# Placement of the token-major MoE tensors `n_tok` and `n_hi` in the two overlaid SBUF regions

A Trainium2 kernel in raw Bass, reviewed for correctness before it was run.

## The reference

~~~python
import jax, jax.numpy as jnp
from jax import lax
import numpy as np
D_MODEL = 1024
BATCH = 1
SEQ = 256
DEPTH = 2
CHUNK = 64
N_META = 16
D_MIX = D_MODEL
HEAD_DIM = 64
N_Q_HEADS = 8
N_KV_HEADS = 2
Q_PER_KV = N_Q_HEADS // N_KV_HEADS
D_ATTN = N_Q_HEADS * HEAD_DIM
D_KV = N_KV_HEADS * HEAD_DIM
WINDOW = 128
WINDOW_CHUNKS = WINDOW // CHUNK
POOL_SIZES = (2, 4, 8, 16)
N_POOL_GROUPS = len(POOL_SIZES)
D_POOL = D_MIX - D_ATTN
POOL_GROUP = D_POOL // N_POOL_GROUPS
D_IN_PROJ = D_ATTN + 2 * D_KV + D_POOL
D_FF = D_MODEL * 7 // 2
N_EXPERTS = 8
TOP_K = 2
N_DENSE = (DEPTH + 1) // 2
N_MOE = DEPTH // 2
EPS = 1e-5
NEG_INF = -1e30
kernel_name = "hymba_swa_sink_pool_moe_trunk"
def rmsnorm(x, g):
    x32 = x.astype(jnp.float32)
    y = x32 * lax.rsqrt(jnp.mean(x32 * x32, axis=-1, keepdims=True) + EPS)
    return (y * g.astype(jnp.float32)).astype(x.dtype)
def sink_softmax(s, sink):
    sink_b = jnp.broadcast_to(sink, s.shape[:-1] + (1,))
    p = jax.nn.softmax(jnp.concatenate([s, sink_b], axis=-1), axis=-1)
    return p[..., :-1]
def chunk_window_attention(q, k, v, sinks):
    b, l, _ = q.shape
    n_chunks = (l - N_META) // CHUNK
    q = q.reshape(b, l, N_KV_HEADS, Q_PER_KV, HEAD_DIM) * (HEAD_DIM ** -0.5)
    k = k.reshape(b, l, N_KV_HEADS, HEAD_DIM)
    v = v.reshape(b, l, N_KV_HEADS, HEAD_DIM)
    sink = sinks.astype(jnp.float32).reshape(N_KV_HEADS, Q_PER_KV)
    qm, km, vm = q[:, :N_META], k[:, :N_META], v[:, :N_META]
    s_meta = jnp.einsum('bqhgd,bkhd->bhgqk', qm, km).astype(jnp.float32)
    p_meta = sink_softmax(s_meta, sink[None, :, :, None, None])
    o_meta = jnp.einsum('bhgqk,bkhd->bqhgd', p_meta.astype(v.dtype), vm)
    o_meta = o_meta.reshape(b, N_META, D_ATTN)
    def to_chunks(t):
        t = jnp.pad(t[:, N_META:], ((0, 0), (WINDOW_CHUNKS * CHUNK, 0), (0, 0), (0, 0)))
        return t.reshape(b, n_chunks + WINDOW_CHUNKS, CHUNK, N_KV_HEADS, HEAD_DIM)
    def banded(t, t_meta):
        tc = to_chunks(t)
        meta_b = jnp.broadcast_to(t_meta[:, None], (b, n_chunks, N_META, N_KV_HEADS, HEAD_DIM))
        bands = [tc[:, i:i + n_chunks] for i in range(WINDOW_CHUNKS + 1)]
        return jnp.concatenate([meta_b] + bands, axis=2)
    kb = banded(k, km)
    vb = banded(v, vm)
    chunk_idx = jnp.arange(n_chunks)[:, None]
    valid = jnp.concatenate(
        [jnp.ones((n_chunks, N_META), dtype=bool)]
        + [jnp.broadcast_to(chunk_idx >= WINDOW_CHUNKS - i, (n_chunks, CHUNK))
           for i in range(WINDOW_CHUNKS + 1)], axis=1)
    qf = q[:, N_META:].reshape(b, n_chunks, CHUNK, N_KV_HEADS, Q_PER_KV, HEAD_DIM)
    s = jnp.einsum('bnqhgd,bnkhd->bnhgqk', qf, kb).astype(jnp.float32)
    s = jnp.where(valid[None, :, None, None, None, :], s, NEG_INF)
    p = sink_softmax(s, sink[None, None, :, :, None, None])
    o = jnp.einsum('bnhgqk,bnkhd->bnqhgd', p.astype(v.dtype), vb)
    o = o.reshape(b, n_chunks * CHUNK, D_ATTN)
    return jnp.concatenate([o_meta, o], axis=1)
def multiscale_pool(u, w_pool, scale):
    b, l, _ = u.shape
    u32 = u.astype(jnp.float32)
    cs = jnp.cumsum(u32, axis=1)
    outs = []
    for gi, w in enumerate(POOL_SIZES):
        sl = slice(gi * POOL_GROUP, (gi + 1) * POOL_GROUP)
        c = cs[..., sl]
        c_lag = jnp.pad(c, ((0, 0), (w, 0), (0, 0)))[:, :l]
        count = jnp.minimum(jnp.arange(1, l + 1), w).astype(jnp.float32)[None, :, None]
        outs.append((c - c_lag) / count - u32[..., sl])
    d = jnp.stack(outs, axis=2).astype(u.dtype)
    y = jnp.einsum('blgc,gcd->blgd', d, w_pool).reshape(b, l, D_POOL)
    return y * scale
def swiglu(x, w_gate, w_up, w_down):
    return (jax.nn.silu(x @ w_gate) * (x @ w_up)) @ w_down
def moe_swiglu(x, w_router, w_gate, w_up, w_down):
    logits = (x @ w_router).astype(jnp.float32)
    top_vals, top_idx = lax.top_k(logits, TOP_K)
    gates = jax.nn.softmax(top_vals, axis=-1)
    gate_full = jnp.sum(jax.nn.one_hot(top_idx, N_EXPERTS, dtype=jnp.float32) * gates[..., None], axis=1)
    gate_full = gate_full.astype(x.dtype)
    y = jnp.zeros_like(x)
    for e in range(N_EXPERTS):
        y = y + gate_full[:, e:e + 1] * swiglu(x, w_gate[e], w_up[e], w_down[e])
    return y
def setup_inputs(seed: int = 0) -> dict:
    key = jax.random.key(seed)
    ks = jax.random.split(key, 20)
    f32 = jnp.float32
    def nrm(k, shape, scale):
        return jax.random.normal(k, shape, f32) * scale
    return {
        "x": nrm(ks[0], (BATCH, SEQ, D_MODEL), 1.0),
        "meta_tokens": nrm(ks[1], (N_META, D_MODEL), 1.0),
        "norm_mix_g": 1.0 + nrm(ks[2], (DEPTH, D_MODEL), 0.02),
        "w_in": nrm(ks[3], (DEPTH, D_MODEL, D_IN_PROJ), D_MODEL ** -0.5),
        "attn_sinks": nrm(ks[4], (DEPTH, N_Q_HEADS), 0.5),
        "pool_w": nrm(ks[5], (DEPTH, N_POOL_GROUPS, POOL_GROUP, POOL_GROUP), POOL_GROUP ** -0.5),
        "pool_scale": 1.0 + nrm(ks[6], (DEPTH, D_POOL), 0.02),
        "w_out": nrm(ks[7], (DEPTH, D_MIX, D_MODEL), D_MIX ** -0.5),
        "norm_ffn_g": 1.0 + nrm(ks[8], (DEPTH, D_MODEL), 0.02),
        "dense_w_gate": nrm(ks[9], (N_DENSE, D_MODEL, D_FF), D_MODEL ** -0.5),
        "dense_w_up": nrm(ks[10], (N_DENSE, D_MODEL, D_FF), D_MODEL ** -0.5),
        "dense_w_down": nrm(ks[11], (N_DENSE, D_FF, D_MODEL), D_FF ** -0.5),
        "moe_w_router": nrm(ks[12], (N_MOE, D_MODEL, N_EXPERTS), D_MODEL ** -0.5),
        "moe_w_gate": nrm(ks[13], (N_MOE, N_EXPERTS, D_MODEL, D_FF), D_MODEL ** -0.5),
        "moe_w_up": nrm(ks[14], (N_MOE, N_EXPERTS, D_MODEL, D_FF), D_MODEL ** -0.5),
        "moe_w_down": nrm(ks[15], (N_MOE, N_EXPERTS, D_FF, D_MODEL), D_FF ** -0.5),
        "final_norm_g": 1.0 + nrm(ks[16], (D_MODEL,), 0.02),
    }
def reference(x, meta_tokens, norm_mix_g, w_in, attn_sinks, pool_w, pool_scale, w_out,
              norm_ffn_g, dense_w_gate, dense_w_up, dense_w_down, moe_w_router,
              moe_w_gate, moe_w_up, moe_w_down, final_norm_g):
    b = x.shape[0]
    meta = jnp.broadcast_to(meta_tokens[None].astype(x.dtype), (b, N_META, D_MODEL))
    h = jnp.concatenate([meta, x], axis=1)
    for layer in range(DEPTH):
        xn = rmsnorm(h, norm_mix_g[layer])
        proj = xn @ w_in[layer]
        q = proj[..., :D_ATTN]
        k = proj[..., D_ATTN:D_ATTN + D_KV]
        v = proj[..., D_ATTN + D_KV:D_ATTN + 2 * D_KV]
        u = proj[..., D_ATTN + 2 * D_KV:]
        a = chunk_window_attention(q, k, v, attn_sinks[layer])
        p = multiscale_pool(u, pool_w[layer], pool_scale[layer])
        h = h + jnp.concatenate([a, p], axis=-1) @ w_out[layer]
        xn = rmsnorm(h, norm_ffn_g[layer])
        if layer % 2 == 0:
            i = layer // 2
            f = swiglu(xn, dense_w_gate[i], dense_w_up[i], dense_w_down[i])
        else:
            i = layer // 2
            f = moe_swiglu(xn.reshape(-1, D_MODEL), moe_w_router[i], moe_w_gate[i],
                           moe_w_up[i], moe_w_down[i]).reshape(h.shape)
        h = h + f
    return rmsnorm(h[:, N_META:], final_norm_g)
_drawn_inputs = setup_inputs
def setup_inputs(seed=0):
    import zlib
    import numpy as np
    out = dict(_drawn_inputs(seed))
    spreads = {}
    factors = {'attn_sinks': 4.841, 'final_norm_g': 2.86}
    for name, (base, spread) in spreads.items():
        noise = np.random.default_rng([zlib.crc32(name.encode()), seed]).standard_normal(out[name].shape)
        drawn = base * np.exp(spread * noise) if base else spread * noise
        out[name] = __import__('jax').numpy.asarray(drawn.astype(out[name].dtype))
    for name, factor in factors.items():
        out[name] = (out[name] * factor).astype(out[name].dtype)
    return out
~~~

## The kernel before

This version failed with a data race:

~~~text
RaceCondition: Single-core race (core 0)
WRITE(n_tok) without proper synchronization with prior op READ(mix_hi) which is PE instruction #3099, but this WRITE is only synchronized with PE instructions through #3097.
Prior Instruction I-4175 :  PE Matmult out=[dt.float32@bank_set+1024:[[4096, 128], [1, 512]]] in=[dt.float32r@w_lo_set+4096:[[6144, 128], [1, 512]], dt.float32r@mix_hi_set+1104:[[2176, 128], [1, 128]]] start_tensor_calc=False stop_tensor_calc=False tile_size=(128, 128) tile_position=(0, 0) 
Current Instruction I-5754 : ACT Activation wait:S[h_tok_ready]>=2 out=[dt.float32@n_tok_set+1024:[[2048, 128], [1, 512]], dt.float32@sums_set+1:[[4, 128], [1, 1]]] in=[dt.float32@h_tok_set+1024:[[2048, 128], [1, 512]], 0, 1, 0] func=ActivationFunctionType.Square  update:S[tok_sum_ready]++1
~~~

Parts that the change does not touch are left out, as marked.

~~~python
from contextlib import ExitStack
import concourse.bass as bass
from concourse import mybir
F32 = mybir.dt.float32
F32R = mybir.dt.float32r
I32 = mybir.dt.int32
U32 = mybir.dt.uint32
ALU = mybir.AluOpType
ACT = mybir.ActivationFunctionType
AXX = mybir.AxisListType.X
P = 128
D = 1024
KT = D // P
META, SEQ, CHUNK = 16, 256, 64
L = META + SEQ
NT = SEQ // P
HEADS, HD = 8, 64
POOL_GROUPS = 4
FF = 3584
STEPS = FF // 512
EXPERTS = 8
EPS = 1e-5
NEG = -1e30
GW = 2048
RAW = 7
SPLIT = 3
MIX_G = 9
FFN_G = 6 * STEPS
FFN0 = MIX_G
MIX1 = MIX_G + FFN_G
MOE = MIX1 + MIX_G
LOADS = 5
CONSTS = 20
WINDOW_STEPS = 12
GAP, CHOSEN, ROUTED = 5, 11, 17
GATED = 24
AHEAD = 2
def build(nc, x_t, gains, sinks, pool_w, pool_scale, final_g, w_router, w_mix, w_ffn, w_moe, out):
    with ExitStack() as ctx:
        def sb(name, shape, dt=F32):
            return ctx.enter_context(nc.sbuf_tensor(name, shape, dt))
        def sem(name):
            return ctx.enter_context(nc.semaphore(name))
        bank = ctx.enter_context(nc.psum_tensor("bank", [P, 8, 512], F32))
        raw = sb("raw", [P, RAW, GW])
        w_hi = sb("w_hi", [P, SPLIT, GW], F32R)
        w_lo = sb("w_lo", [P, SPLIT, GW], F32R)
        h_t = sb("h_t", [P, KT, L])
        gain = sb("gain", [P, 4, KT])
        sink = sb("sink", [P, 2 * HEADS])
        pw = sb("pw", [P, 2 * POOL_GROUPS, P])
        pscale = sb("pscale", [P, 2 * POOL_GROUPS])
        router = sb("router", [P, KT, EXPERTS])
        g_final = sb("g_final", [P, D])
        eps = sb("eps", [P, 1])
        ones = sb("ones", [P, P])
        ident = sb("ident", [P, P])
        before = sb("before", [P, P])
        slot_no = sb("slot_no", [P, P])
        expert_no = sb("expert_no", [P, NT, EXPERTS])
        mask = sb("mask", [P, NT, L])
        head_count = sb("head_count", [P, POOL_GROUPS, META])
        inv_count = sb("inv_count", [P, POOL_GROUPS, META])
        sums = sb("sums", [P, 2, NT])
        total = sb("total", [P, NT])
        rms = sb("rms", [P, 2])
        rstd2 = sb("rstd2", [P, 2])
        rstd = sb("rstd", [P, L])
        rms_t = sb("rms_t", [P, L])
        rms_v = sb("rms_v", [P, NT + 1])
        rstd_v = sb("rstd_v", [P, NT + 1])
        with ExitStack() as r1:
            sq, xn_hi, xn_lo = (r1.enter_context(nc.sbuf_tensor(n, [P, KT, L], t))
                                for n, t in (("sq", F32), ("xn_hi", F32R), ("xn_lo", F32R)))
        with ExitStack() as r1:
            h_tok, n_hi, n_lo = (r1.enter_context(nc.sbuf_tensor(n, [P, NT, D], t))
                                 for n, t in (("h_tok", F32), ("n_hi", F32R), ("n_lo", F32R)))
        sb("region1", [P, 3 * KT * L])
        with ExitStack() as r2:
            def r(name, shape, dt=F32):
                return r2.enter_context(nc.sbuf_tensor(name, shape, dt))
            mix_hi = r("mix_hi", [P, KT, L], F32R)
            mix_lo = r("mix_lo", [P, KT, L], F32R)
            u_pad = r("u_pad", [P, POOL_GROUPS, META + L])
            win_a = r("win_a", [P, POOL_GROUPS, META + L])
            win_b = r("win_b", [P, POOL_GROUPS, META + L])
            pooled = r("pooled", [P, POOL_GROUPS, L])
            q_t = r("q_t", [P, HEADS // 2, L])
            k_t = r("k_t", [P, L])
            v_tok = r("v_tok", [P, NT + 1, P])
            prob = r("prob", [P, 3, L])
            prob_t = r("prob_t", [P, 2, NT + 1, P])
            row_max = r("row_max", [P, 24])
            neg_max = r("neg_max", [P, 24])
            exp_sum = r("exp_sum", [P, 24])
            exp_sink = r("exp_sink", [P, 24])
            den = r("den", [P, 24])
            inv_den = r("inv_den", [P, 24])
        with ExitStack() as r2:
            ff_hi = r2.enter_context(nc.sbuf_tensor("ff_hi", [P, 4, 2, L], F32R))
            ff_lo = r2.enter_context(nc.sbuf_tensor("ff_lo", [P, 4, 2, L], F32R))
            ff_silu = r2.enter_context(nc.sbuf_tensor("ff_silu", [P, 2, L], F32))
            ff_h = r2.enter_context(nc.sbuf_tensor("ff_h", [P, 2, L], F32))
        with ExitStack() as r2:
            def r(name, shape, dt=F32):
                return r2.enter_context(nc.sbuf_tensor(name, shape, dt))
            n_tok = r("n_tok", [P, NT, D])
            xr = r("xr", [P, KT, SEQ])
            xg = r("xg", [P, KT, P])
            xg_hi = r("xg_hi", [P, KT, P], F32R)
            xg_lo = r("xg_lo", [P, KT, P], F32R)
            pick = r("pick", [P, NT, P], F32R)
            pick_t = r("pick_t", [P, NT * P], F32R)
            gate_col = r("gate_col", [P, NT])
            slot_gate = r("slot_gate", [P, 1])
            e_silu = r("e_silu", [P, 512])
            e_h = r("e_h", [P, 512])
            ht_hi = r("ht_hi", [P, 4, P], F32R)
            ht_lo = r("ht_lo", [P, 4, P], F32R)
            y = r("y", [P, 2, 512])
            y_hi = r("y_hi", [P, 2, 512], F32R)
            y_lo = r("y_lo", [P, 2, 512], F32R)
            lg, top, oh1, oh2, ga, gb, chosen, posa = (
                r(n, [P, NT, EXPERTS]) for n in
                ("lg", "top", "oh1", "oh2", "ga", "gb", "chosen", "posa"))
            top_at = r("top_at", [P, NT, EXPERTS], U32)
            top_no = r("top_no", [P, NT, 2])
            gap, e2, den2, g1, g2 = (r(n, [P, NT]) for n in ("gap", "e2", "den2", "g1", "g2"))
            gates = r("gates", [P, 2 * EXPERTS + 1, NT])
            place = r("place", [P, 2 * EXPERTS + 1, NT])
            most = r("most", [P, 1])
            rounds_f = r("rounds_f", [P, 1])
            rounds = r("rounds", [P, 1], I32)
        x_loaded = [sem("x_loaded0"), sem("x_loaded1")]
        consts_loaded = sem("consts_loaded")
        loaded = [sem(f"loaded{s}") for s in range(RAW)]
        consts_built = sem("consts_built")
        hi_ready = sem("hi_ready")
        lo_ready = sem("lo_ready")
        weights_done = sem("weights_done")
        squares_ready = sem("squares_ready")
        square_sum_ready = sem("square_sum_ready")
        rms_ready = sem("rms_ready")
        rstd_ready = sem("rstd_ready")
        square_part = sem("square_part")
        v_evicted = sem("v_evicted")
        gate_scaled = sem("gate_scaled")
        up_scaled = sem("up_scaled")
        total_ready = sem("total_ready")
        gain_loaded = sem("gain_loaded")
        xn_hi_ready = sem("xn_hi_ready")
        xn_lo_ready = sem("xn_lo_ready")
        proj_evicted = sem("proj_evicted")
        window_step = sem("window_step")
        inv_count_ready = sem("inv_count_ready")
        zeros_ready = sem("zeros_ready")
        pooled_ready = sem("pooled_ready")
        scores_ready = sem("scores_ready")
        masked_ready = sem("masked_ready")
        neg_max_ready = sem("neg_max_ready")
        exp_ready = sem("exp_ready")
        exp_sink_ready = sem("exp_sink_ready")
        den_ready = sem("den_ready")
        inv_den_ready = sem("inv_den_ready")
        prob_ready = sem("prob_ready")
        prob_t_psum = sem("prob_t_psum")
        prob_t_main = sem("prob_t_main")
        prob_t_meta = sem("prob_t_meta")
        head_out_ready = sem("head_out_ready")
        pool_out_ready = sem("pool_out_ready")
        mix_hi_ready = sem("mix_hi_ready")
        mix_lo_ready = sem("mix_lo_ready")
        out_added = sem("out_added")
        silu_ready = sem("silu_ready")
        ff_h_ready = sem("ff_h_ready")
        ff_hi_ready = sem("ff_hi_ready")
        ff_lo_ready = sem("ff_lo_ready")
        down_part = sem("down_part")
        down_added = sem("down_added")
        out_tok_psum = sem("out_tok_psum")
        h_tok_ready = sem("h_tok_ready")
        tok_sum_ready = sem("tok_sum_ready")
        tok_rms_ready = sem("tok_rms_ready")
        tok_rstd_ready = sem("tok_rstd_ready")
        n_tok_ready = sem("n_tok_ready")
        n_hi_ready = sem("n_hi_ready")
        n_lo_ready = sem("n_lo_ready")
        xr_psum = sem("xr_psum")
        xr_ready = sem("xr_ready")
        xr_late_ready = sem("xr_late_ready")
        logits_psum = sem("logits_psum")
        route_step = sem("route_step")
        gap_exp_ready = sem("gap_exp_ready")
        places_psum = sem("places_psum")
        pick_ready = sem("pick_ready")
        gate_col_ready = sem("gate_col_ready")
        slots_psum = sem("slots_psum")
        slots_ready = sem("slots_ready")
        gathered_psum = sem("gathered_psum")
        xg_ready = sem("xg_ready")
        xg_hi_ready = sem("xg_hi_ready")
        xg_lo_ready = sem("xg_lo_ready")
        e_silu_ready = sem("e_silu_ready")
        e_h_ready = sem("e_h_ready")
        ht_psum = sem("ht_psum")
        ht_hi_ready = sem("ht_hi_ready")
        ht_lo_ready = sem("ht_lo_ready")
        y_ready = sem("y_ready")
        y_hi_ready = sem("y_hi_ready")
        y_lo_ready = sem("y_lo_ready")
        scattered_psum = sem("scattered_psum")
        scatter_added = sem("scatter_added")
        out_ready = sem("out_ready")
        stored = sem("stored")
        NORM_GAIN = (0, 2, 1)
        def tile_cols(t):
            return slice(META + t * P, META + (t + 1) * P) if t < NT else slice(0, META)
        def key_blocks(t):
            blocks = [(NT, 0, META)]
            if t < NT:
                blocks += [(kt, META + kt * P, META + (kt + 1) * P) for kt in range(t + 1)]
            return blocks
        def units(l):
            return [(t, j, b) for t in range(NT + 1 - l) for j in range(HEADS // 2) for b in range(2)]
        UNIT0 = (0, len(units(0)))
        PAIR0 = (0, len(units(0)) // 2)
        MIXED0 = (0, len(units(0)) // 2 + POOL_GROUPS)
        def ffn_gate(n, s):
            return FFN0 + 2 * s + (0 if n == 0 else 4 + 6 * (n - 1))
        def e_gate(n):
            return 0 if n == 0 else 4 + 6 * (n - 1)
        def e_down(n):
            return 8 + 6 * n if n < STEPS - 1 else FFN_G - 2
        block = ctx.enter_context(nc.Block())
        @block.sync
        def _(sp):
            def load(g, src, i=None):
                if g >= RAW or i is not None:
                    sp.wait_ge(lo_ready, g - RAW + 1 + (0 if i is None else FFN_G * i))
                sp.dma_start(raw[:, g % RAW, :], src).then_inc(loaded[g % RAW], 16)
            sp.dma_start(gain[:], gains).then_inc(gain_loaded, 16)
            for b in range(2):
                sp.dma_start(h_t[:, 4 * b:4 * b + 4, :], x_t[:, 4 * b:4 * b + 4, :]).then_inc(x_loaded[b], 16)
            load(0, w_mix[0, 0])
            load(1, w_mix[0, 1])
            sp.dma_start(sink[:], sinks.partition_broadcast(P)).then_inc(consts_loaded, 16)
            load(2, w_mix[0, 2])
            sp.dma_start(pw[:], pool_w).then_inc(consts_loaded, 16)
            sp.dma_start(pscale[:], pool_scale).then_inc(consts_loaded, 16)
            sp.dma_start(router[:], w_router).then_inc(consts_loaded, 16)
            sp.dma_start(g_final[:], final_g.partition_broadcast(P)).then_inc(consts_loaded, 16)
            for g in range(3, MIX_G):
                load(g, w_mix[0, g])
            for g in range(FFN_G):
                load(FFN0 + g, w_ffn[g])
            for g in range(MIX_G):
                load(MIX1 + g, w_mix[1, g])
            for g in range(RAW):
                load(MOE + g, w_moe[0, g])
            sp.wait_ge(route_step, ROUTED)
            end = sp.value_load(rounds[0:1, 0:1], min_val=EXPERTS, max_val=2 * EXPERTS)
            with sp.Fori(0, end) as i:
                this = sp.snap(i % EXPERTS)
                for g in range(RAW, FFN_G):
                    load(MOE + g, w_moe[this, g], i)
                following = sp.snap((i + 1) % EXPERTS)
                with sp.If(i < end - 1):
                    for g in range(RAW):
                        load(MOE + FFN_G + g, w_moe[following, g], i)
                with sp.Else():
                    sp.nop()
                sp.nop()
            for t in range(NT):
                sp.wait_ge(out_ready, t + 1)
                sp.dma_start(out[t * P:(t + 1) * P, :], n_tok[:, t, :]).then_inc(stored, 16)
            sp.wait_ge(stored, 16 * NT)
        @block.gpsimd
        def _(pool):
            pool.memset(eps[:], EPS).then_inc(consts_built, 1)
            pool.memset(ones[:], 1.0).then_inc(consts_built, 1)
            pool.memset(ident[:], 0.0).then_inc(consts_built, 1)
            pool.memset(before[:], 1.0).then_inc(consts_built, 1)
            pool.memset(mask[:], 0.0).then_inc(consts_built, 1)
            pool.memset(u_pad[:, :, 0:META], 0.0).then_inc(consts_built, 1)
            pool.memset(win_a[:, :, 0:META], 0.0).then_inc(consts_built, 1)
            pool.memset(win_b[:, :, 0:META], 0.0).then_inc(consts_built, 1)
            pool.iota(slot_no[:], [[1, P]], base=0, channel_multiplier=0,
                      allow_small_or_imprecise_dtypes=True).then_inc(consts_built, 1)
            pool.iota(expert_no[:], [[0, NT], [1, EXPERTS]], base=0, channel_multiplier=0,
                      allow_small_or_imprecise_dtypes=True).then_inc(consts_built, 1)
            pool.iota(head_count[:], [[0, POOL_GROUPS], [1, META]], base=1, channel_multiplier=0,
                      allow_small_or_imprecise_dtypes=True).then_inc(consts_built, 1)
            pool.wait_ge(consts_built, 11)
            pool.affine_select(ident[:], ident[:], [[-1, P]], ALU.not_equal, 1.0, base=0,
                               channel_multiplier=1).then_inc(consts_built, 1)
            pool.affine_select(before[:], before[:], [[1, P]], ALU.is_gt, 0.0, base=0,
                               channel_multiplier=-1).then_inc(consts_built, 1)
            pool.wait_ge(consts_built, 13)
            pool.memset(mask[0:64, 0, META + CHUNK:META + 2 * CHUNK], NEG).then_inc(consts_built, 1)
            pool.wait_ge(consts_built, 14)
            pool.memset(mask[0:64, 1, META + 3 * CHUNK:L], NEG).then_inc(consts_built, 1)
            pool.wait_ge(consts_built, 15)
            pool.memset(mask[64:128, 1, META:META + CHUNK], NEG).then_inc(consts_built, 1)
            pool.wait_ge(consts_built, 16)
            for g in range(POOL_GROUPS):
                pool.tensor_scalar(head_count[:, g, :], head_count[:, g, :], float(2 << g), None,
                                   ALU.min).then_inc(consts_built, 1)
# ... lines 308 to 337 left out
        def _(pe):
# ... lines 339 to 501 left out
            for kp in range(4):
                pe.wait_ge(h_tok_ready, 2 if kp < 2 else 4)
                for k in range(2):
                    for t in range(NT):
                        m = pe.transpose(bank[:, 4 + kp, (NT * k + t) * P:(NT * k + t + 1) * P],
                                         h_tok[:, t, (2 * kp + k) * P:(2 * kp + k + 1) * P], ident[:])
                m.then_inc(xr_psum, 1)
            pe.wait_ge(xr_ready, 4)
# ... lines 510 to 524 left out
            def gather(r):
                pe.wait_ge(pick_ready, NT * r + NT)
                for b in range(2):
                    for k in range(4):
                        cols = slice((4 * b + k) * P, (4 * b + k + 1) * P)
                        for t in range(NT):
                            pe.matmul(bank[:, 5 + b, k * P:(k + 1) * P], n_hi[:, t, cols], pick[:, t, :],
                                      start=t == 0, stop=False)
                            m = pe.matmul(bank[:, 5 + b, k * P:(k + 1) * P], n_lo[:, t, cols],
                                          pick[:, t, :], start=False, stop=t == NT - 1)
                    m.then_inc(gathered_psum, 1)
# ... lines 536 to 612 left out
        def _(act):
# ... lines 614 to 730 left out
            def token_squares(n, t, source):
                act.activation(source, h_tok[:, t, 512 * n:512 * n + 512], ACT.Square,
                               accum_out=sums[:, n, t:t + 1]).then_inc(tok_sum_ready, 1)
            def token_rms(first):
# ... lines 735 to 740 left out
            for n in range(2):
                for t in range(NT):
                    act.wait_ge(h_tok_ready, NT * n + t + 1)
                    token_squares(n, t, n_tok[:, t, 512 * n:512 * n + 512])
            token_rms(0)
            for k in range(4):
                turned(k)
            act.wait_ge(tok_rstd_ready, 1)
            for t in range(NT):
                act.activation(n_tok[:, t, :], h_tok[:, t, :], ACT.Copy,
                               scale=rstd2[:, t:t + 1]).then_inc(n_tok_ready, 1)
                if t == 0:
                    act.wait_ge(n_tok_ready, 1)
                    act.activation(n_hi[:, 0, :], n_tok[:, 0, :], ACT.Copy).then_inc(n_hi_ready, 1)
            act.wait_ge(n_tok_ready, 2)
            act.activation(n_hi[:, 1, :], n_tok[:, 1, :], ACT.Copy).then_inc(n_hi_ready, 1)
            act.wait_ge(route_step, GAP)
            act.activation(e2[:], gap[:], ACT.Exp).then_inc(gap_exp_ready, 1)
# ... lines 759 to 808 left out
            for n in range(2):
                for t in range(NT):
                    act.wait_ge(scatter_added, 4 * end + NT * n + t + 2)
                    token_squares(n, t, n_tok[:, t, 512 * n:512 * n + 512])
            token_rms(1)
        @block.vector
        def _(dve):
# ... lines 816 to 994 left out
            for n in range(2):
                for t in range(NT):
                    dve.wait_ge(out_tok_psum, 2 * n + t + 1)
                    dve.tensor_copy(h_tok[:, t, 512 * n:512 * n + 512], bank[:, 2 * n + t, :]
                                    ).then_inc(h_tok_ready, 1)
            def token_rstd(first):
# ... lines 1001 to 1069 left out
            for t in range(NT):
                dve.wait_ge(n_hi_ready, t + 1)
                dve.tensor_tensor(n_lo[:, t, :], n_tok[:, t, :], n_hi[:, t, :].bitcast(F32),
                                  ALU.subtract).then_inc(n_lo_ready, 1)
            dve.wait_ge(gap_exp_ready, 1)
# ... lines 1075 to 1094 left out
            def add_round(r):
                dve.wait_ge(scatter_added, 4 * r + 5)
                for c in range(2):
                    for t in range(NT):
                        dve.wait_ge(scattered_psum, 4 * r + 2 * c + t + 5)
                        dve.tensor_tensor(h_tok[:, t, 512 * c:512 * c + 512], h_tok[:, t, 512 * c:512 * c + 512],
                                          bank[:, (5, 6, 7, 2)[2 * c + t], :], ALU.add).then_inc(scatter_added, 1)
            with dve.Fori(0, end) as i:
# ... lines 1103 to 1155 left out
            for t in range(NT):
                dve.scalar_tensor_tensor(n_tok[:, t, :], h_tok[:, t, :], rstd2[:, t:t + 1], g_final[:],
                                         ALU.mult, ALU.mult).then_inc(out_ready, 1)
def kernel(x, meta_tokens, norm_mix_g, w_in, attn_sinks, pool_w, pool_scale, w_out, norm_ffn_g,
# ... lines 1160 to 1221 left out
    args = [nc.dram_tensor(n, a.shape, mybir.dt.from_np(a.dtype), kind="ExternalInput").ap()
            for n, a in arrays.items()]
    out = nc.dram_tensor("out", (SEQ, D), F32, kind="ExternalOutput").ap()
# ... lines 1225 to 1228 left out
~~~

## The change

The kernel overlays several phases on two SBUF regions: norm tensors and the token-major residual share region 1, while mixer, dense FFN and MoE tensors share region 2. The token norm starts its squares as soon as each half of the last output projection lands in `h_tok`, and uses `n_tok` as scratch while PE still reads `mix_hi`. The change exchanges two equal-sized tensors. `n_tok` moves beside `h_tok` in region 1, whose old contents are finished by then, and `n_hi`, first written later, takes the old place of `n_tok` in region 2.

~~~diff
--- before.py
+++ after.py
@@ -72,10 +72,10 @@
         with ExitStack() as r1:
             sq, xn_hi, xn_lo = (r1.enter_context(nc.sbuf_tensor(n, [P, KT, L], t))
                                 for n, t in (("sq", F32), ("xn_hi", F32R), ("xn_lo", F32R)))
         with ExitStack() as r1:
-            h_tok, n_hi, n_lo = (r1.enter_context(nc.sbuf_tensor(n, [P, NT, D], t))
-                                 for n, t in (("h_tok", F32), ("n_hi", F32R), ("n_lo", F32R)))
+            h_tok, n_tok, n_lo = (r1.enter_context(nc.sbuf_tensor(n, [P, NT, D], t))
+                                  for n, t in (("h_tok", F32), ("n_tok", F32), ("n_lo", F32R)))
         sb("region1", [P, 3 * KT * L])
         with ExitStack() as r2:
             def r(name, shape, dt=F32):
                 return r2.enter_context(nc.sbuf_tensor(name, shape, dt))
@@ -103,9 +103,9 @@
             ff_h = r2.enter_context(nc.sbuf_tensor("ff_h", [P, 2, L], F32))
         with ExitStack() as r2:
             def r(name, shape, dt=F32):
                 return r2.enter_context(nc.sbuf_tensor(name, shape, dt))
-            n_tok = r("n_tok", [P, NT, D])
+            n_hi = r("n_hi", [P, NT, D], F32R)
             xr = r("xr", [P, KT, SEQ])
             xg = r("xg", [P, KT, P])
             xg_hi = r("xg_hi", [P, KT, P], F32R)
             xg_lo = r("xg_lo", [P, KT, P], F32R)
~~~

## The check

The check is the build for the chip, then a run in the instruction-level simulator with its race detector on. The run must end, and the outputs must be finite and agree with the reference within bounds. The ways it can end:

A. it passes
B. a data race: two accesses to the same memory (SBUF, PSUM or DRAM) that nothing orders, a PSUM bank conflict among them
C. a semaphore race: a wait that different increments can meet, or an increment or clear that is not ordered with a wait and can change what the wait sees
D. deadlock or hang: instructions wait on each other for ever, whether the build finds the cycle, the simulator stops, or the run times out
E. NaN or inf turns up in an output or on the way
F. wrong values: finite, but they differ from the reference by more than the check allows
G. a read of memory that was never written or still holds another tile's data, or an access out of bounds
H. the build refuses the kernel: no space, an operand or instruction that the hardware rules do not allow, or a check of the builder such as low-precision accumulation
I. the chip stops the program with an error

## The review, before the run

**Layout.** Region 1 holds `sq` at words 0–2175, `xn_hi` at 2176–4351 and `xn_lo` at 4352–6527. The token view is now `h_tok` 0–2047, `n_tok` 2048–4095, `n_lo` 4096–6143, inside `sb("region1", [P, 3 * KT * L])` = 6528. In region 2, `n_hi` takes words 0–2047, over `mix_hi` (0–2175) and `ff_hi`. Both tensors have 2048 four-byte words, so no other offset moves and total space is unchanged. The dtype tuple still pairs `n_tok` with F32 and `n_lo` with F32R, and `n_hi` stays F32R.

**The reported race.** ACT's square for n=0, t=1 waits for `h_tok_ready` ≥ 2. That orders it only after PE's first two output groups, while the n=1 groups still read `mix_hi`. The scratch is no longer in region 2, so this pair is gone.

**New overlap of `n_tok` with `sq` and `xn_hi`; deserves the least trust.** The earliest write needs `h_tok_ready` ≥ 1, hence `out_tok_psum` ≥ 1.
- PE reads `sq` and `xn_hi` for layer 1's norm and input projection. The first output group sums over attention and pool channels, so those reads precede it in PE's stream.
- DVE work on the residual split precedes DVE's `h_tok` copies in its own order.
- ACT's or GpSimd's writes in that phase, if any, are consumed by PE or DVE before the output projection. The chain through PE and DVE back to ACT covers them, ACT's own write-after-write included.
- Layer 1's second norm is token-major, so `sq` and `xn_hi` should not be needed again. The producers are in omitted lines, which leaves some risk.

**New overlap of `n_hi` with `mix_hi`.** The Trainium skill, in "Trainium Architecture — The Big Picture", says engines run in parallel and synchronize only through semaphores, so ACT program order alone would not protect PE's reads. Before any `n_hi` write, ACT has passed `act.wait_ge(h_tok_ready, NT * n + t + 1)` with n=t=1, value 4. DVE's fourth copy waited for `out_tok_psum` ≥ 4, so all four output groups have finished reading `mix_hi`. `tok_rstd_ready` and `n_tok_ready` come later still. Safe.

**Normalisation chain.** The copy into `n_tok` follows the squares through `tok_rstd_ready`. Each `n_hi` copy waits for `n_tok_ready` 1 or 2. DVE's subtraction waits for `n_hi_ready`, which implies `n_tok` too. Both DVE inputs start at partition 0, so the mixed-quadrant hazard in the skill's "VectorE: DVE Perf Modes" does not arise.

**Expert loop.** `gather` reads `n_hi` and `n_lo` every round. `n_hi` is separate from `xr`, `xg`, `pick`, `y` and the routing tensors, and `n_tok` is separate from `h_tok` and `n_lo`. No round overwrites an operand needed later.

**Final norm.** `add_round(r)` requires `scatter_added` ≥ 4r+5 and adds four. A closing `add_round(end - 1)` would start at 4·end+1 and reach 4·end+5. ACT waits for 4·end + 2n + t + 2, which gives 4·end+2 through 4·end+5 and matches the c, t order. DVE's old `n_tok` reads precede those increments. DVE's final `n_tok` writes follow ACT's scratch through the rstd chain, and each store waits for `out_ready`.

**PSUM.** Output groups use banks 0–3 and transposes banks 4–7. Transposes with kp < 2 read columns 0–511 and need exactly the first two copies; the others wait for 4. The edit touches none of this.

**Deadlock, uninitialised reads, numerics.** No wait or increment changes, and no arithmetic changes. Scratch squares are overwritten before `n_tok` is used as data. The remaining doubt is code past the earlier stopping point, which the preceding failed run did not validate.

Chances: A 79%, B 8%, C 2%, D 3%, E 1%, F 4%, G 1%, H 1%, I 1%.

Forecast: A.

## The result

The version passed the check.

## Why

The diff changes two placements and no instruction, wait or increment. It therefore had to remove the old overlap without making a new unordered one.

**The old race.** The failing write is ACT's square into `n_tok_set+1024`, words 1024–1535, under `wait:S[h_tok_ready]>=2`. The failing read is PE's on `mix_hi_set+1104`, words 1104–1231. Both tensors began region 2, so these ranges overlapped. The PE matmul writes `bank_set+1024`, which is bank 2. DVE copies `bank[:, 2 * n + t, :]`, so bank 2 is the n=1, t=0 output group. A wait for two copies cannot cover that group. With `n_tok` in region 1, the two no longer share bytes.

**`n_hi` on `mix_hi`.** `n_hi` now holds words 0–2047 of region 2, over the same `mix_hi`. Its first write follows `act.wait_ge(h_tok_ready, NT * n + t + 1)` at n=1, t=1, which is value 4. DVE's fourth copy waited for `out_tok_psum` ≥ 4, so every output group has finished. PE's reads of `ff_hi`, in the same bytes, belong to layer 0's dense FFN and come earlier in its stream. Had ACT written `n_hi` with no later wait than `h_tok_ready` ≥ 2, a race like the reported one would be expected.

**`n_tok` on `sq` and `xn_hi`.** `n_tok` takes words 2048–4095 of region 1, and its first write needs only `h_tok_ready` ≥ 1. `n_hi`, the former tenant, was written much later, so this early write is the new exposure. The first output group depends on the input projection, so PE's reads of `sq` and `xn_hi` should lie before it, though their loops are in lines left out and the dataflow alone does not force every one of them (`key_blocks(0)` leaves out the second token tile). The chain `out_tok_psum`, DVE's copy, `h_tok_ready` then carries that order to ACT. The tool message shows that the detector credits the ACT write with a prefix of PE's stream, "through #3097"; it does not say which wait supplied that credit. A later layer-1 use of `xn_hi` would have broken it.

**Space.** Both tensors are `[P, NT, D]` of four-byte elements, 2048 words each. Region 1 still holds 3 × 2048 = 6144 words within the reserved 3 × 2176 = 6528. Adding `n_tok` there without moving `n_hi` out would have needed 8192 words. Those views would have run past the reservation into region 2.

**Later reuse.** `gather` reads `n_hi` and `n_lo` in every round, and neither shares bytes with another MoE tensor listed in its region. The closing squares reuse `n_tok` only from `scatter_added` ≥ 4·end + 2. Its last shown reader before that is DVE's subtraction into `n_lo`.

**What decides, and what stays open.** The earlier version raced and this one passed, and only the two placements differ. The producers of `sq` and `xn_hi`, the output projection loop and the closing `add_round` call stand in lines left out. Their order is inferred from the dataflow and the pass. Keeping the old layout and making every square wait for `h_tok_ready` ≥ 4 was not run.

## On a chip

Nothing shown ran on a chip, so F32R rounding and the real interleaving of the engines remain open. The Trainium skill, in "PSUM — Partial Sum Buffer", says two engines on one bank and quadrant at once raise an error and can return wrong data. The code shown makes DVE wait for `out_tok_psum` before it copies each of banks 0–3, but PE's output loop and other uses of PSUM stand in lines left out.

## The review in hindsight

The review called the pass. The deciding step was to treat the exchange as two new overlaps instead of one removed race, and to compare when each tensor is first written. For `n_hi` it counted ACT's waits up to value 4 and tied that to all four output groups, which closes the very bytes that raced before.

It also placed the least trust where the exposure grew: `n_tok` is written at `h_tok_ready` ≥ 1, much earlier than `n_hi` was in those bytes. It said plainly that the producers were in omitted lines.

There is a small gap. It states that `n_hi` lies "over `mix_hi` (0–2175) and `ff_hi`" but then argues only the `mix_hi` part. The `ff_hi` part needed one more sentence: layer 0's dense FFN precedes the output groups in PE's stream. It could also have used the tool message's `bank_set+1024` to identify the n=1, t=0 group instead of saying only that "the n=1 groups still read `mix_hi`".

## What to carry to other kernels

When tensors exchange places in overlaid memory, check each new tenant separately: take its earliest write, including scratch uses, and find the wait that covers the last access each engine makes to each old tenant of those bytes. A scratch write may come long before the tensor's main use, as the squares did here. A wait that covers one group of a loop does not cover later groups that read the same operand; count the semaphore value against the last group.
